# A change to a kernel

A Trainium2 kernel in raw Bass. Each change is traced through the code before it is run; then its result is given, and at the end why.

## The inputs

From the reference program:

~~~python
D_MODEL = 1024
BATCH = 1
SEQ = 512
DEPTH = 2
DEC_BATCH = 8
DEC_SEQ = 4
PAST_LEN = 4096
PAGE_SIZE = 128
N_MIXERS = 2
N_HGRN = (DEPTH + N_MIXERS - 1) // N_MIXERS
N_GDN = DEPTH // N_MIXERS
HGRN_HEADS = 8
HGRN_DK = 128
HGRN_DV = D_MODEL // HGRN_HEADS
HGRN_F = HGRN_HEADS * HGRN_DK
HGRN_IN = 2 * HGRN_F + 2 * D_MODEL
GDN_HEADS = 8
GDN_DK = 128
GDN_DV = 128
GDN_QK = GDN_HEADS * GDN_DK
GDN_V = GDN_HEADS * GDN_DV
GDN_CONV = 4
GDN_CONV_DIM = 2 * GDN_QK + GDN_V
GDN_IN = GDN_CONV_DIM + GDN_V + 2 * GDN_HEADS
D_FF = 4 * D_MODEL
CHUNK = 64
EPS = 1e-6
LB_FLOOR = 1e-30
kernel_name = "hgrn2_gated_deltanet_hybrid_step"
F32 = jnp.float32
_drawn_inputs = setup_inputs
def setup_inputs(seed: int = 0) -> dict:
    key = jax.random.key(seed)
    ks = jax.random.split(key, 20)
    def nrm(k, shape, scale):
        return jax.random.normal(k, shape, F32) * scale
    dt = jnp.exp(jax.random.uniform(ks[15], (N_GDN, GDN_HEADS), F32,
                                    math.log(1e-3), math.log(1e-1)))
    return {
        "x_prompt": nrm(ks[0], (BATCH, SEQ, D_MODEL), 1.0),
        "x_sample": nrm(ks[1], (DEC_BATCH, DEC_SEQ, D_MODEL), 1.0),
        "state_hgrn": nrm(ks[2], (N_HGRN, DEC_BATCH, HGRN_HEADS, HGRN_DK, HGRN_DV), 0.5),
        "state_gdn": nrm(ks[3], (N_GDN, DEC_BATCH, GDN_HEADS, GDN_DK, GDN_DV), 0.1),
        "state_gdn_conv": nrm(ks[4], (N_GDN, DEC_BATCH, GDN_CONV - 1, GDN_CONV_DIM), 1.0),
        "norm_mix": 1.0 + nrm(ks[5], (DEPTH, D_MODEL), 0.02),
        "norm_mlp": 1.0 + nrm(ks[6], (DEPTH, D_MODEL), 0.02),
        "norm_final": 1.0 + nrm(ks[7], (D_MODEL,), 0.02),
        "hgrn_w_in": nrm(ks[8], (N_HGRN, D_MODEL, HGRN_IN), D_MODEL ** -0.5),
        "hgrn_lb": nrm(ks[9], (N_HGRN, HGRN_F), 0.5),
        "hgrn_out_norm": 1.0 + nrm(ks[10], (N_HGRN, HGRN_DV), 0.02),
        "hgrn_w_out": nrm(ks[11], (N_HGRN, D_MODEL, D_MODEL), D_MODEL ** -0.5),
        "gdn_w_in": nrm(ks[12], (N_GDN, D_MODEL, GDN_IN), D_MODEL ** -0.5),
        "gdn_conv_w": nrm(ks[13], (N_GDN, GDN_CONV, GDN_CONV_DIM), GDN_CONV ** -0.5),
        "gdn_A_log": jnp.log(jax.random.uniform(ks[14], (N_GDN, GDN_HEADS), F32, 1.0, 16.0)),
        "gdn_dt_bias": dt + jnp.log(-jnp.expm1(-dt)),
        "gdn_out_norm": 1.0 + nrm(ks[16], (N_GDN, GDN_DV), 0.02),
        "gdn_w_out": nrm(ks[17], (N_GDN, GDN_V, D_MODEL), GDN_V ** -0.5),
        "mlp_w_up": nrm(ks[18], (DEPTH, D_MODEL, D_FF), D_MODEL ** -0.5),
        "mlp_w_down": nrm(ks[19], (DEPTH, D_FF, D_MODEL), D_FF ** -0.5),
    }
def setup_inputs(seed=0):
    import zlib
    import numpy as np
    out = dict(_drawn_inputs(seed))
    spreads = {}
    factors = {'norm_final': 8.191, 'hgrn_out_norm': 2.827, 'gdn_out_norm': 23.871, 'norm_mlp': 2.753}
    for name, (base, spread) in spreads.items():
        noise = np.random.default_rng([zlib.crc32(name.encode()), seed]).standard_normal(out[name].shape)
        drawn = base * np.exp(spread * noise) if base else spread * noise
        out[name] = __import__('jax').numpy.asarray(drawn.astype(out[name].dtype))
    for name, factor in factors.items():
        out[name] = (out[name] * factor).astype(out[name].dtype)
    return out
~~~

## The kernel

This version passes the check below. Parts that the changes do not touch are left out, as marked.

~~~python
from contextlib import ExitStack
import numpy as np
import concourse.bass as bass
from concourse import mybir
F32 = mybir.dt.float32
F32R = mybir.dt.float32r
U8 = mybir.dt.uint8
ALU = mybir.AluOpType
ACT = mybir.ActivationFunctionType
ds = bass.ds
P = 128
D = 1024
KT = D // P
TP = 512
NSEQ, SLEN = 8, 4
TS = NSEQ * SLEN
T = TP + TS
HALF = T // 2
NC = TP // P
H = 8
# ... lines 21 to 26 left out
XW = CONV - 1
SB0 = XW + TP
SROW = XW + SLEN
XPW = SB0 + NSEQ * SROW
YW = XPW - XW
# ... lines 32 to 37 left out
C_W = C_HSEL + H
CU_HALF = len(LEVELS) * (T // 2)
WS_ROWS = 22
# ... lines 41 to 47 stand in the diff
def shape_constants():
    cf = np.zeros((P, C_W), np.float32)
    p = np.arange(P)
# ... lines 51 to 56 left out
    first = np.where(t < TP, t % P == 0, (t - TP) % SLEN == 0)
    cf[:, C_RESET:C_RESET + T] = ~first
# ... lines 59 to 76 left out
        self.sem, self.names, self.at = sem, names, 0
    def did(self, instruction, name):
        assert self.names[self.at % len(self.names)] == name, (self.names[self.at % len(self.names)], name)
        self.at += 1
        instruction.then_inc(self.sem, 1)
    def after(self, name, i):
        return i * len(self.names) + (self.names.index(name) + 1)
def fixed(eng, value):
    return value if isinstance(value, int) else eng.to_reg(value)
def build(nc, x_prompt, x_sample, state_hgrn, state_gdn, state_conv, norm_mix, norm_mlp, norm_final, hgrn_w_in,
          hgrn_lb, hgrn_out_norm, hgrn_w_out, gdn_w_in, gdn_conv_w, gdn_A_log, gdn_dt_bias, gdn_out_norm, gdn_w_out,
          mlp_w_up, mlp_w_down, const_f, const_u, y_prompt, y_sample, hgrn_p, hgrn_s, gdn_p, gdn_s, conv_p, conv_s):
    with ExitStack() as ctx:
# ... lines 90 to 110 left out
        rstd = sb("rstd", [P, T])
# ... lines 112 to 128 left out
        pr = sb("pr", [P, 3, XPW])
        ng = sb("ng", [P, 3, XPW])
# ... lines 131 to 133 left out
        gd = rows(["nQ", "nK", "nV", "work", "G", "beta", "eG", "dec",
# ... lines 135 to 150 left out
        hist = sb("hist", [P, 3, XW * NSEQ])
        cstash = sb("cstash", [P, 3, XW * (NSEQ + 1)])
        cout = sb("cout", [XW * (NSEQ + 1), 3, P])
# ... lines 154 to 157 left out
        rr = ctx.enter_context(nc.psum_tensor("rr", [P, 4, 512], F32))
# ... lines 159 to 162 left out
        unit_out = sem("unit_evacuated")
# ... lines 164 to 173 left out
        VS = dict(
# ... lines 175 to 177 left out
            ha=["cols", "fneg", "fls", "fb", "cd", "nabs", "cmax", "qneg", "qls", "lf", "gneg", "gls", "Q", "K", "scan",
                "bd", "gate"],
            hr=["qe", "kd", "d1", "adiag", "d2", "kl1", "d4", "kl2", "pred1", "d8", "kl4", "pred2", "d16", "kl8", "pred4",
# ... lines 181 to 188 stand in the diff
            up=["s0"] + levels([(f"s{k}", f"lo{k - 1}") for k in range(1, KT)]) + [f"lo{KT - 1}"],
            y=["y"], ys=["y"],
        )
        SS = dict(
            init=["lb1", "lb2", "lb3"],
            norm=[f"sq{k}" for k in range(KT)] + ["ln", "rstd"], normf=[f"sq{k}" for k in range(KT)] + ["ln", "rstd"],
# ... lines 195 to 202 stand in the diff
            y=["e"], ys=["e"],
        )
        TT = dict(
# ... lines 206 to 208 left out
            gp=["cols"],
            ga=["cin", "gb", "bb", "ssk", "kk", "ssq", "qk", "stash", "t0"],
            gr=["x2", "dt2", "tr2", "vT", "x4", "dt4", "tr4", "sks", "x8", "dt8", "tr8", "x16", "dt16", "tr16",
                "srt", "x32", "dt32", "tr32", "svn", "x64", "dt64", "tr64", "os",
# ... lines 213 to 217 left out
        st = {}
# ... lines 219 to 223 left out
        for kind, key in [("init", "init"), ("x", "x"), ("xs", "xs"), ("norm", "n0"), ("norm", "n1"), ("norm", "n2"),
                          ("norm", "n3"), ("normf", "n4"), ("ha", "ha"), ("hr", "hr"), ("gp", "gp"), ("ga", "ga"),
# ... lines 226 to 228 left out
        def halves(ap):
            return ap.rearrange("p (a n) -> p a n", a=2)
# ... lines 231 to 243 left out
        U_AB = U_MLP0 + 2 * KT * NGRP
        U_GIN = U_AB + 1
# ... lines 246 to 317 left out
        def _(pool):
# ... lines 319 to 331 left out
            with pool.Fori(1, U_AB // 4) as n:
# ... lines 333 to 335 left out
            with pool.Fori(U_AB // 4, U_END // 4) as n:
# ... lines 337 to 341 left out
        def _(pe):
            mm = nc.tensor.matmul
            def tiles(U, r, j, hi, lo, k0, k1, k_ready=None):
                u, s = r + (U + j), (U + j) % SPLIT
                if k0 == 0:
                    pe.wait_ge(w_split, u * 2 + 2)
                    pe.wait_ge(unit_out, u + 1)
                for k in range(k0, k1):
# ... lines 350 to 353 left out
                            last = mm(pj[:, s, b, 0:HALF], w[:, s, k, :], v[:, k, b * HALF:(b + 1) * HALF],
                                      start=(k == 0 and a == 0), stop=(k == KT - 1 and a == 2))
                if k1 == KT:
# ... lines 357 to 366 stand in the diff
            def sum_features(bank, src, start=True, stop=True):
                for b in range(2):
                    last = mm(rr[:, bank + b, 0:HALF], ones[:], src[:, b * HALF:(b + 1) * HALF], start=start, stop=stop)
# ... lines 370 to 400 left out
            def hgrn_rec(h, more):
                (v, s, t), va = st["hr"], st["ha"][0]
                Q, K, val, qe, kd, A, KL, vT, kdT = (hg[n] for n in ("Q", "K", "val", "qe", "kd", "A", "KL", "vT", "kdT"))
# ... lines 404 to 416 left out
                pe.wait_ge(va.sem, va.after("K", h))
                pe.wait_ge(st["ha"][1].sem, st["ha"][1].after("ebd", h))
                for c in range(NC):
                    cols = slice(c * P, (c + 1) * P)
# ... lines 421 to 459 left out
                for c in range(NC):
                    cols = slice(c * P, (c + 1) * P)
                    last = mm(rr[:, 1, cols], vT[:, cols], A[:, cols], start=True, stop=(c == 0))
                    if c:
                        last = mm(rr[:, 1, cols], Sp[:, c - 1, :], qe[:, cols], start=False, stop=True)
                t.did(last, "o")
                more(4)
                pe.wait_ge(s.sem, s.after("sq", h))
                t.did(sum_features(2, hg["sq"]), "ss")
            def gdn_pre():
# ... lines 470 to 474 left out
                t.did(tr(rr[0:TS, 3, 0:P], gt4[:, TP:T]), "cols")
# ... lines 476 to 480 left out
            def gdn_prepare(slot, h):
                v, s, t = st["ga"]
                nQ, nK, work = gd["nQ"], gd["nK"], gd["work"]
                if slot == "L1":
                    loaded = fixed(pe, h * 16 + 16)
                    pe.wait_ge(c_in, 16 * N_CONST)
                    pe.wait_ge(cv_in, loaded)
                    for g in range(3):
                        last = tr(rr[:, 3, SVN + g * 32:SVN + g * 32 + XW * NSEQ], cin[:, g, :])
                    t.did(last, "cin")
                if slot in ("L3", "L4"):
                    g, name = (0, "gb") if slot == "L3" else (1, "bb")
                    pe.wait_ge(s.sem, s.after("G" if g else "hist", h))
                    pe.wait_ge(v.sem, v.after("gsel", h))
                    for b in range(2):
# ... lines 496 to 521 stand in the diff
                        last = tr(rr[0:n, 2 + g // 2, g % 2 * P:(g % 2 + 1) * P], cstash[:, g, :])
                    t.did(last, "stash")
            def gdn_first_inverse(h, *bank_left):
                v, s, t = st["ga"]
                Tt = gd["Tt"]
                pe.wait_ge(v.sem, v.after("tt1", h))
                for c in range(NC):
                    cols = slice(c * P, (c + 1) * P)
# ... lines 530 to 545 stand in the diff
                        cols = slice(c * P, (c + 1) * P)
                        last = mm(rr[:, 0, c * 64:(c + 1) * 64], NL[:, cols], first_half(Tm[:, cols], m),
                                  start=True, stop=True)
# ... lines 549 to 552 left out
                    more(2)
                    pe.wait_ge(s.sem, s.after(f"x{m}", h))
                    for c in range(NC):
                        last = mm(rr[:, 0, 256 + c * 64:256 + (c + 1) * 64], Tt[:, c * P:(c + 1) * P],
                                  X[:, c * 64:(c + 1) * 64], start=True, stop=True)
                    if smp:
# ... lines 559 to 565 stand in the diff
                        last = tr(rr[:, 1, cols], Tm[:, cols])
                    if smp:
                        last = tr(rr[0:TS, 0, 0:TS], Tm[0:TS, TP:T])
                    t.did(last, f"tr{m}")
                    if m == 2:
                        pe.wait_ge(va.sem, va.after("gate", h))
                        for c in range(NC):
                            last = tr(rr[:, 2 + c // 2, c % 2 * P:(c % 2 + 1) * P], gd["nV"][:, c * P:(c + 1) * P])
                        t.did(last, "vT")
                    if m == 4:
                        pe.wait_ge(v.sem, v.after("vb", h))
                        if nxt is not None:
                            pe.wait_ge(sa.sem, sa.after("hist", nxt))
                        for c in range(NC):
                            tr(rr[:, 2 + c // 2, c % 2 * P:(c % 2 + 1) * P], K[:, c * P:(c + 1) * P])
                        tr(rr[0:TS, 2, SRT:SRT + P], K[:, TP:T])
                        pe.wait_ge(st_in, h * 16 + 16 * (H + 1))
                        for b in range(NSEQ):
                            last = mm(rr[:, 2, SKS + b * SLEN:SKS + (b + 1) * SLEN], S0[:, b, :],
                                      K[:, TP + b * SLEN:TP + (b + 1) * SLEN], start=True, stop=True)
# ... lines 586 to 588 left out
                    if m == 16:
                        held((v, "sr3", h), *([] if nxt is None else [(sa, "G", nxt)]))
                        t.did(tr(rr[0:TS, 2, SRT:SRT + P], rt[:]), "srt")
                    if m == 32:
                        held((s, "rs", h), *([] if nxt is None else [(sa, "bb", nxt)]))
                        t.did(mm(rr[0:TS, 3, SVN:SVN + P], Tt[0:TS, TP:T], X[0:TS, RS:RS + P], start=True, stop=True), "svn")
                    if m == 64:
                        pe.wait_ge(s.sem, s.after("vns", h))
                        mm(rr[:, 2, OS:OS + TS], X[0:TS, VNS:VNS + P], A[0:TS, TP:T], start=True, stop=False)
                        for b in range(NSEQ):
                            last = mm(rr[:, 2, OS + b * SLEN:OS + (b + 1) * SLEN], S0[:, b, :],
                                      qe[:, TP + b * SLEN:TP + (b + 1) * SLEN], start=False, stop=(b == NSEQ - 1))
                        t.did(last, "os")
                    if nxt is not None:
                        if m == 2:
                            pe.wait_ge(v.sem, v.after("vb", h))
                        gdn_prepare(f"L{n + 1}", nxt)
# ... lines 606 to 616 stand in the diff
                    if c:
                        last = mm(rr[:, 1, cols], Sp[:, c - 1, :], qe[:, cols], start=False, stop=True)
                    if c == NC - 1:
                        t.did(last, "o")
                    if nxt is not None:
                        if c == 0:
                            pe.wait_ge(s.sem, s.after("os", h))
# ... lines 624 to 634 stand in the diff
                t.did(sum_features(2, gd["sq"]), "ss")
            def out_proj(U, key):
                v = st[key][0]
                with pe.Fori(0, 2) as i:
                    for j in range(4):
                        pe.wait_ge(v.sem, v.after("lo", H - 1))
                        unit(U, i * 4, j, oh, ol)
            def mlp(U, nkey, ukey):
                v = st[ukey][0]
                with pe.Fori(0, NGRP) as g:
                    for j in range(KT):
                        unit(U, g * (2 * KT), j, xh, xl, wait_norm(nkey) if j == 0 else None)
                    for j in range(KT):
                        unit(U, g * (2 * KT), KT + j, oh, ol,
# ... lines 649 to 653 left out
            with pe.Fori(0, H - 1) as h:
                hgrn_rec(h, head_projections(U_HIN, h + 1))
# ... lines 656 to 659 left out
            norm("n2")
            unit(U_AB, 0, 0, xh, xl, wait_norm("n2"))
            gdn_pre()
# ... lines 663 to 674 stand in the diff
            norm("n4")
            v, s, t = st["y"]
            for i in range(NC):
# ... lines 678 to 683 left out
            v2, s2, t2 = st["ys"]
            pe.wait_ge(v2.sem, v2.after("y", 0))
# ... lines 686 to 690 left out
        def _(act):
# ... lines 692 to 696 left out
            s.did(f(lbt[:, 3], lbt[:, 3], ACT.Exp), "lb1")
# ... lines 698 to 700 left out
            def norm(key, u_before):
                _, s, t = st[key]
                if u_before is None:
                    act.wait_ge(st["xs"][0].sem, 1)
                else:
                    act.wait_ge(unit_out, unit_done(u_before))
                for k in range(KT):
                    if k >= 2:
                        sem_of(t, f"sum{k - 2}", 0)
                    s.did(f(sq[:, k % 2], xT[:, k], ACT.Square), f"sq{k}")
# ... lines 711 to 719 left out
            def hgrn_prepare(slot, h):
# ... lines 721 to 733 left out
                if slot == 5:
                    sem_of(v, "qneg", h)
                    s.did(f(ng[:, 0, 0:T], ng[:, 0, 0:T], ACT.Exp), "qexp")
                    sem_of(s, "qexp", h)
                    s.did(f(ng[:, 0, 0:T], ng[:, 0, 0:T], ACT.Ln, bias=1.0), "qln")
                if slot == 6:
                    sem_of(v, "qls", h)
# ... lines 741 to 794 left out
            def gdn_pre():
# ... lines 796 to 805 left out
                s.did(f(gt4[64:64 + H], B[0:H, 3], ACT.Exp), "el")
                s.did(f(gt4[96:96 + H], gt4[0:H], ACT.Exp), "eg")
                sem_of(t, "cols", 0)
                f(gcol[:, 0:NC].rearrange("p c (r x) -> p (c r) x", x=H), blocks(rr[:, 2, :], 32)[:, :, 0:H], ACT.Copy)
                s.did(f(blocks(gcol[0:TS, NC], H), blocks(rr[0:TS, 3, 0:P], 32)[:, :, 0:H], ACT.Copy), "cols")
            def sample_rows(slot):
                return blocks(xp[:, slot, SB0:XPW], SROW)
            def put_history(slot, g):
                return f(sample_rows(slot)[:, :, 0:XW], blocks(hist[:, g, :], XW), ACT.Copy)
            def first_tap(name, slot, g, h, past="past"):
                v, s, t = st["ga"]
                sem_of(s, past, h)
                act.wait_ge(unit_out, (h * 4 + (U_GIN + GDN_ORDER.index(g))) + 3)
                f(cstash[:, g, 0:XW], xp[:, slot, TP:TP + XW], ACT.Copy)
                f(blocks(cstash[:, g, XW:], XW), sample_rows(slot)[:, :, SLEN:SROW], ACT.Copy)
                s.did(f(pr[:, slot, 0:YW], xp[:, slot, 0:YW], ACT.Copy, scale=hcw[:, 0, g:g + 1]), name)
            def soft(row, w, exp, ln):
                s = st["ga"][1]
                s.did(f(ng[:, row, 0:w], ng[:, row, 0:w], ACT.Exp), exp[0])
                sem_of(s, *exp)
                s.did(f(ng[:, row, 0:w], ng[:, row, 0:w], ACT.Ln, bias=1.0), ln)
            def norm_scale(row, ln, rn, h):
                s = st["ga"][1]
                s.did(f(halves(row), rr[:, 2:4, 0:HALF], ACT.Ln, bias=epsc[:, 0:1]), ln)
                sem_of(s, ln, h)
                s.did(f(row, row, ACT.Exp, scale=-0.5), rn)
            def gdn_prepare(slot, h):
                v, s, t = st["ga"]
                work, G, dec = gd["work"], gd["G"], gd["dec"]
                if slot == "L1":
                    sem_of(t, "cin", h)
                    last = f(hist[:], rr[:, 3, SVN:SVN + 96].rearrange("p (g x) -> p g x", g=3)[:, :, 0:XW * NSEQ], ACT.Copy)
                    s.did(last, "hist")
                    if not (isinstance(h, int) and h == H - 1):
                        load_conv(h + 1)
                    sem_of(s, "hist", h)
# ... lines 842 to 889 stand in the diff
                    n = XW * (NSEQ + 1)
                    f(cout[:, 0:2].rearrange("r g p -> r (g p)"), rr[0:n, 2, 0:2 * P], ACT.Copy)
                    s.did(f(cout[:, 2], rr[0:n, 3, 0:P], ACT.Copy), "cout")
                    sem_of(s, "cout", h)
# ... lines 894 to 906 stand in the diff
                sem_of(t, "t0", h)
                f(gd["Tm"][:, 0:TP], rr[:, 1, :], ACT.Copy)
                s.did(f(gd["Tm"][0:TS, TP:T], rr[0:TS, 2, 0:TS], ACT.Copy), "tm0")
            def gdn_head(h, nxt):
                v, s, t = st["gr"]
                X, Tt, VN, oo, sqr = (gd[n] for n in ("X", "Tt", "VN", "oo", "sq"))
                act.wait_ge(st_out, h * 32 + 32 * H)
                load_state(state_gdn, h)
                for n, m in enumerate(LEVELS[1:], 1):
                    sem_of(t, f"x{m}", h)
                    last = f(X[:, 0:TP // 2], rr[:, 0, 0:TP // 2], ACT.Copy)
                    if m in SLEVELS:
                        last = f(X[0:TS, TP // 2:T // 2], rr[0:TS, 1, 0:TS // 2], ACT.Copy)
                    s.did(last, f"x{m}")
                    sem_of(t, f"tr{m}", h)
                    last = f(Tt[:, 0:TP], rr[:, 1, :], ACT.Copy)
# ... lines 923 to 938 stand in the diff
                    s.did(f(VN[:, c * P:(c + 1) * P], rr[:, 0, P:2 * P], ACT.Copy), f"vn{c}")
                    if nxt is not None:
                        gdn_prepare(f"C{c}", nxt)
                sem_of(t, "o", h)
                s.did(f(oo[:, 0:TP], rr[:, 1, :], ACT.Copy), "oo")
                sem_of(s, "oo", h)
# ... lines 945 to 951 stand in the diff
                s.did(f(sqr, sqr, ACT.Exp, scale=-0.5), "rn")
                sem_of(v, "sn1", h)
                store_states(gdn_p, gdn_s, h)
                sem_of(v, "og", h)
                s.did(f(oh[:, ds(h, 1)].rearrange("p o n -> p (o n)"), oo, ACT.Copy), "hi")
            def mlp(key):
                v, s, _ = st[key]
                with act.Fori(0, NGRP) as g:
                    for k in range(KT):
                        sem_of(v, f"s{k}", g)
                        s.did(f(oh[:, k], B[:, 2 + k % 2], ACT.Copy), f"hi{k}")
# ... lines 963 to 966 left out
            with act.Fori(0, H - 1) as h:
# ... lines 968 to 972 left out
            norm("n2", U_AB - 1)
            gdn_pre()
# ... lines 975 to 981 stand in the diff
            gdn_head(H - 1, None)
            norm("n3", U_MLP1 - 1)
# ... lines 984 to 986 left out
            for i in range(NC):
# ... lines 988 to 990 left out
                s.did(f(xrow[i % 2].rearrange("p (a n) -> p a n", a=2), rr[:, 2:4, :], ACT.Copy), "e")
                sem_of(s, "e", i)
                act.dma_start(y_prompt[0, i * P:(i + 1) * P, :], xrow[i % 2]).then_inc(y_out[i % 2], 16)
            v2, s2, t2 = st["ys"]
            sem_of(t2, "t", 0)
            act.wait_ge(y_out[0], 16 * (NC // 2))
            s2.did(f(xrow[NC % 2][0:TS].rearrange("p (a n) -> p a n", a=2), rr[0:TS, 2:4, :], ACT.Copy), "e")
# ... lines 998 to 1004 left out
        def _(dve):
# ... lines 1006 to 1010 left out
            def after(steps, name, i):
                dve.wait_ge(steps.sem, steps.after(name, i))
# ... lines 1013 to 1015 left out
            nc.vector.memset(epsc[:], EPS).then_inc(unit_out, 2)
# ... lines 1017 to 1041 left out
            v2, _, t2 = st["xs"]
            after(t2, "t", 0)
            v2.did(cp(xT[:, :, TP:T], rr[:, 2, 0:KT * TS].rearrange("p (k n) -> p k n", n=TS)), "copy")
            def norm(key, wcol, u_before):
# ... lines 1046 to 1048 left out
                else:
                    dve.wait_ge(unit_out, unit_done(u_before))
# ... lines 1051 to 1056 left out
            def computed(U, r, j):
                dve.wait_ge(w_used, r + (U + j + 1))
                return psum_out((U + j) % SPLIT)
# ... lines 1060 to 1090 left out
            def negative_abs(row, w):
                return stt(out=ng[:, row, 0:w], in0=pr[:, row, 0:w], scalar=-1.0, in1=pr[:, row, 0:w], op0=ALU.mult,
                           op1=ALU.min)
            def log_sigmoid(row, w):
                return stt(out=ng[:, row, 0:w], in0=pr[:, row, 0:w], scalar=0.0, in1=ng[:, row, 0:w], op0=ALU.min,
                           op1=ALU.subtract)
            def hgrn_prepare(slot, h):
                v, s, t = st["ha"]
                T1 = xp[:, 0, XW:XW + T]
                def evacuate(j, dst):
                    tt(halves(dst), computed(U_HIN, h * 4, j), halves(rstd[:]), ALU.mult).then_inc(unit_out, 1)
                def evacuated(j):
                    dve.wait_ge(unit_out, h * 4 + (U_HIN + j + 3))
# ... lines 1104 to 1145 left out
            def hgrn_head(h, nxt):
                (v, s, t), (va, sa, ta) = st["hr"], st["ha"]
                Q, K, val, b, eb, qe, kd, dd, KL, A = (hg[n] for n in ("Q", "K", "val", "b", "eb", "qe", "kd", "dd",
# ... lines 1149 to 1175 left out
                for n, m in enumerate(LEVELS):
# ... lines 1177 to 1187 left out
                    if m == 16:
                        after(t, "dS", h)
                        dve.wait_ge(st_in, h * 16 + 16)
                        for c in range(NC):
                            end = c * P + P - 1
# ... lines 1193 to 1211 left out
            def gdn_pre():
# ... lines 1213 to 1215 left out
                tt(halves(b[0]), computed(U_AB, 0, 0)[0:64], halves(rstd[0:64]), ALU.mult).then_inc(unit_out, 1)
                dve.wait_ge(unit_out, unit_done(U_AB))
# ... lines 1218 to 1230 left out
            def gdn_prepare(slot, h):
                v, s, t = st["ga"]
                nQ, nK, nV, work, G, dec = (gd[n] for n in ("nQ", "nK", "nV", "work", "G", "dec"))
                of_head = lambda r: gcol[:, :, H * r:H * (r + 1)][:, :, ds(h, 1)]
                def evacuate(j, row):
                    ps = computed(U_GIN, h * 4, j)
                    cut = TP - HALF
                    tt(xp[:, row, XW:XW + HALF], ps[:, 0], rstd[:, 0:HALF], ALU.mult)
                    tt(xp[:, row, XW + HALF:XW + TP], ps[:, 1, 0:cut], rstd[:, HALF:TP], ALU.mult)
                    tt(blocks(xp[:, row, SB0:XPW], SROW)[:, :, XW:SROW], blocks(ps[:, 1, cut:HALF], SLEN),
                       blocks(rstd[:, TP:T], SLEN), ALU.mult).then_inc(unit_out, 1)
                def convolve(name, tap, row, g):
                    after(s, tap, h)
                    for j in range(1, CONV):
                        if j > 1:
                            after(v, f"{name}{j - 1}", h)
                        v.did(stt(out=pr[:, row, 0:YW], in0=xp[:, row, j:j + YW], scalar=hcw[:, j, g:g + 1],
                                  in1=pr[:, row, 0:YW], op0=ALU.mult, op1=ALU.add), f"{name}{j}")
                    after(v, f"{name}3", h)
                    v.did(negative_abs(row, YW), f"{name}neg")
                def silu(name, row, dst):
                    after(s, f"{name}sig", h)
                    tt(dst[:, 0:TP], pr[:, row, 0:TP], ng[:, row, 0:TP], ALU.mult)
                    v.did(tt(blocks(dst[:, TP:T], SLEN), blocks(pr[:, row, SB0:XPW], SROW)[:, :, 0:SLEN],
                             blocks(ng[:, row, SB0:XPW], SROW)[:, :, 0:SLEN], ALU.mult), f"{name}s")
                def decayed(bank, name):
                    dst = work if name == "kkd" else dec
# ... lines 1258 to 1263 stand in the diff
                       .rearrange("p j g o -> p j (g o)"))
                    v.did(cp(gnext[:], of_head(0).rearrange("p c o -> p (c o)")), "cols")
# ... lines 1266 to 1316 stand in the diff
                    Tt, NL = gd["Tt"], gd["NL"]
                    cp(blocks(Tt[:, 0:TP], P), over_chunks(eye))
                    v.did(cp(Tt[0:TS, TP:T], cf[0:TS, C_EYE:C_EYE + TS]), "tt0")
                    ready = fixed(dve, v.after("tt0", h))
# ... lines 1321 to 1323 left out
                    v.did(pred(second_half(Tt[0:TS, TP:T], 1), blocks(mask[0:TS, 0, 0, TP // 2:T // 2], 1),
                               second_half(NL[0:TS, TP:T], 1)), "tt1")
                if slot == "move":
                    after(v, "qkd", h)
                    tt(blocks(gd["A"][:, 0:TP], P), blocks(dec[:, 0:TP], P), over_chunks(cf[:, C_INCL:C_INCL + P]), ALU.mult)
                    v.did(tt(gd["A"][0:TS, TP:T], dec[0:TS, TP:T], cf[0:TS, C_INCLS:C_INCLS + TS], ALU.mult), "A")
                    after(v, "qn", h)
                    v.did(tt(gd["qe"], nQ, gd["eG"], ALU.mult), "qe")
                    for r in range(4):
                        cp(gcols[:, :, r:r + 1], of_head(r))
                    cp(eGs[:, 0:NC], blocks(gd["eG"][:, 0:TP], P)[:, :, P - 1])
                    cp(eGs[:, NC:], gd["eG"][:, TP:T])
                    v.did(cp(betas[:], gd["beta"][:, TP:T]), "cols2")
# ... lines 1337 to 1339 left out
                if slot == "gate":
                    after(s, "zsig", h)
                    v.did(tt(gd["gate"], pr[:, 2, 0:T], ng[:, 2, 0:T], ALU.mult), "gate")
            def gdn_head(h, nxt):
                (v, s, t), (va, sa, ta) = st["gr"], st["ga"]
                Tm, vT, kdT = gd["Tm"], gd["vT"], gd["kdT"]
                after(va, "nbe", h)
                def turned(dst, col, name):
                    for a in range(2):
# ... lines 1349 to 1354 stand in the diff
                    ready = fixed(dve, t.after(f"dt{m}", h))
                    dve.wait_ge(c_in, 16 * N_CONST)
                    dve.wait_ge(t.sem, ready)
# ... lines 1358 to 1365 left out
                    if m == 4:
# ... lines 1367 to 1371 left out
                        v.did(tt(rt[:], gd["nV"][:, TP:T], rt[:], ALU.subtract), "sr2")
                        after(v, "sr2", h)
                        v.did(tt(rt[:], rt[:], betas[:], ALU.mult), "sr3")
                    if nxt is not None:
                        gdn_prepare(f"L{n}", nxt)
                for c in range(NC):
                    if c:
                        after(t, f"ks{c}", h)
# ... lines 1380 to 1385 left out
                    if c == 0:
                        after(s, "vns", h)
                        after(t, "tr64", h)
                        v.did(apart(gd_vbig, gd["X"][0:TS, VNS:VNS + P]), "vbig")
# ... lines 1390 to 1406 left out
            def out_proj(U):
                with dve.Fori(0, 2) as i:
                    for j in range(4):
                        x = xT[:, ds(i * 4 + j, 1)].rearrange("p o (a n) -> p (o a) n", a=2)
                        tt(x, x, computed(U, i * 4, j), ALU.add).then_inc(unit_out, 1)
            def mlp(U, nkey, key):
                v, s, _ = st[key]
                after(st[nkey][1], "rstd", 0)
                with dve.Fori(0, NGRP) as g:
# ... lines 1416 to 1419 left out
                    for k in range(KT):
                        tt(halves(B[:, k % 2]), computed(U, r, k), halves(rstd[:]), ALU.mult).then_inc(unit_out, 1)
                        dve.wait_ge(unit_out, r + (U + k + 3))
# ... lines 1423 to 1427 left out
                    for k in range(KT):
                        tt(halves(xT[:, k]), halves(xT[:, k]), computed(U, r, KT + k), ALU.add).then_inc(unit_out, 1)
# ... lines 1430 to 1485 left out
~~~

## The check

Each version is built for the chip and then run in the instruction-level simulator with its race detector on. The run must end, and the outputs must be finite and agree with the reference within bounds. A version can fail by a data race, a semaphore race, a deadlock, NaN or inf, wrong values, a read of memory that it has not written, or a refusal by the build. The simulator fills memory that was never written with NaN and refuses most reads of bytes that still belong to an earlier tile.

## Change 1, to the kernel above

~~~diff
--- before.py
+++ after.py
@@ -41,7 +41,7 @@
 HGRN_ORDER = [1, 0, 3, 2]
 GDN_ORDER = [1, 0, 2, 3]
 Q_ROW, K_ROW, V_ROW = 0, 1, 2
-GDN_SLOTS = ["L1", "L2", "L3", "L4", "L5", "L6", "C0", "C1", "C2", "C3"]
+GDN_SLOTS = ["L0", "L1", "L2", "L3", "L4", "L5", "L6", "C0", "C1", "C2", "C3"]
 SKS, OS, SRT = 288, 320, 352
 SVN = 288
 RS, VNS = T // 2, T // 2 + P
@@ -181,8 +181,8 @@
                 "d32", "kl16", "pred8", "S0", "S1", "S2", "S3", "d64", "kl32", "pred16", "vbig", "sdec", "kl64", "pred32",
                 "snew", "pred64", "on", "og", "lo"],
             gp=["x", "neg", "ls", "g", "g2", "scan", "dl"],
-            ga=["cols", "gsel", "k1", "k2", "k3", "kneg", "dec", "kls", "q1", "q2", "q3", "qneg", "ks", "qls", "kn", "kb",
-                "v1", "v2", "v3", "vneg", "qs", "kkd", "vls", "vs", "qn", "nl", "qkd", "zneg", "zls", "tt0", "tt1", "A",
+            ga=["cols", "gsel", "k1", "k2", "k3", "kneg", "kls", "q1", "q2", "q3", "qneg", "dec", "ks", "qls", "kn", "kb",
+                "v1", "v2", "v3", "vneg", "qs", "kkd", "vls", "vs", "qn", "zneg", "qkd", "nl", "zls", "tt0", "tt1", "A",
                 "qe", "cols2", "nbe", "gate"],
             gr=["pred2", "vb", "pred4", "kdt", "kdts", "sr1", "sr2", "sr3", "pred8", "pred16", "pred32", "pred64",
                 "S0", "vbig", "sdec", "r1", "S1", "r2", "S2", "r3", "S3", "sn0", "sn1", "on", "og", "lo"],
@@ -195,8 +195,9 @@
             ha=["fexp", "fln", "kexp", "cexp", "cln", "qexp", "qln", "qsig", "gexp", "gln", "gsig", "ebd"],
             hr=["e1", "e2", "e4", "vT", "kdT", "e8", "kdTs", "e16", "e32", "os", "e64", "oo", "sq", "ln", "rn", "hi"],
             gp=["A", "exp", "ln", "be", "el", "eg", "cols"],
-            ga=["hist", "past", "ktap", "G", "kexp", "kln", "bb", "eG", "qtap", "vhist", "dec", "ksig", "sqk", "qexp", "qln", "lnk",
-                "rnk", "vtap", "qsig", "vexp", "vln", "sqq", "vsig", "lnq", "rnq", "zexp", "zln", "cout", "K", "tm0", "zsig"],
+            ga=["hist", "past", "ktap", "kexp", "kln", "qtap", "G", "vhist", "ksig", "qexp", "qln", "bb", "eG", "dec",
+                "sqk", "lnk", "rnk", "vtap", "qsig", "sqq", "vexp", "vln", "vsig", "lnq", "rnq", "zexp", "zln", "cout",
+                "zsig", "K", "tm0"],
             gr=["x2", "tt2", "x4", "tt4", "x8", "tt8", "x16", "tt16", "rs", "x32", "tt32", "vns", "x64", "tt64", "os",
                 "vn0", "vn1", "vn2", "vn3", "oo", "sq", "ln", "rn", "hi"],
             up=[f"hi{k}" for k in range(KT)],
@@ -357,10 +358,10 @@
                     last.then_inc(w_used, 1)
             def unit(U, r, j, hi, lo, k_ready=None):
                 tiles(U, r, j, hi, lo, 0, KT, k_ready)
-            def head_projections(U, h):
-                done = [0]
+            def head_projections(U, h, first=0, end=4):
+                done = [first * KT]
                 def more(n):
-                    for i in range(done[0], min(done[0] + n, 4 * KT)):
+                    for i in range(done[0], min(done[0] + n, end * KT)):
                         tiles(U, h * 4, i // KT, xh, xl, i % KT, i % KT + 1)
                     done[0] += n
                 return more
@@ -496,26 +497,26 @@
                         last = mm(rr[:, 2 + b, 0:HALF], cf[:, C_IND + g * P:C_IND + (g + 1) * P],
                                   work[:, b * HALF:(b + 1) * HALF], start=True, stop=True)
                     t.did(last, name)
-                if slot == "L6":
+                if slot == "L5":
                     pe.wait_ge(s.sem, s.after("sqk", h))
                     t.did(sum_features(2, work), "ssk")
-                if slot == "C0":
+                if slot == "L6":
                     pe.wait_ge(v.sem, v.after("kb", h))
                     for c in range(NC):
                         cols = slice(c * P, (c + 1) * P)
                         mm(rr[:, 2 + c // 2, c % 2 * P:(c % 2 + 1) * P], nK[:, cols], work[:, cols], start=True, stop=True)
                     t.did(mm(rr[0:TS, 2, 2 * P:2 * P + TS], nK[:, TP:T], work[:, TP:T], start=True, stop=True), "kk")
-                if slot == "C1":
+                if slot == "C0":
                     pe.wait_ge(s.sem, s.after("sqq", h))
                     pe.wait_ge(v.sem, v.after("kkd", h))
                     t.did(sum_features(2, gd["G"]), "ssq")
-                if slot == "C2":
+                if slot == "C1":
                     pe.wait_ge(v.sem, v.after("qn", h))
                     for c in range(NC):
                         cols = slice(c * P, (c + 1) * P)
                         mm(rr[:, 2 + c // 2, c % 2 * P:(c % 2 + 1) * P], nK[:, cols], nQ[:, cols], start=True, stop=True)
                     t.did(mm(rr[0:TS, 3, 2 * P:2 * P + TS], nK[:, TP:T], nQ[:, TP:T], start=True, stop=True), "qk")
-                if slot == "C3":
+                if slot == "C2":
                     held((v, "qkd", h))
                     for g in range(3):
                         n = XW * (NSEQ + 1)
@@ -530,16 +531,15 @@
                     tr(rr[:, 1, cols], Tt[:, cols])
                 held((v, "tt1", h), *bank_left)
                 t.did(tr(rr[0:TS, 2, 0:TS], Tt[0:TS, TP:T]), "t0")
-            def gdn_rec(h, nxt, more):
+            def gdn_rec(h, nxt, more, later):
                 (v, s, t), (va, sa, ta) = st["gr"], st["ga"]
                 K, qe, A, NL, Tm, Tt, X, kdT, vT, VN = (gd[n] for n in ("K", "qe", "A", "NL", "Tm", "Tt", "X", "kdT",
                                                                         "vT", "VN"))
                 for n, m in enumerate(LEVELS[1:]):
                     smp = m in SLEVELS
-                    more(6 if n == 0 else 1)
                     if n == 0:
                         pe.wait_ge(sa.sem, sa.after("tm0", h))
-                        pe.wait_ge(va.sem, va.after("qe", h))
+                        pe.wait_ge(va.sem, va.after("A", h))
                     else:
                         pe.wait_ge(s.sem, s.after(f"tt{LEVELS[n]}", h))
                     for c in range(NC):
@@ -559,7 +559,7 @@
                         last = mm(rr[0:TS, 1, TS // 2:TS], Tt[0:TS, TP:T], X[0:TS, TP // 2:T // 2],
                                   start=True, stop=True)
                     t.did(last, f"dt{m}")
-                    more(2)
+                    more(1)
                     pe.wait_ge(v.sem, v.after(f"pred{m}", h))
                     for c in range(NC):
                         cols = slice(c * P, (c + 1) * P)
@@ -606,11 +606,14 @@
                 pe.wait_ge(s.sem, s.after("tt64", h))
                 for c in range(NC):
                     cols = slice(c * P, (c + 1) * P)
+                    later(1)
                     if c:
                         pe.wait_ge(v.sem, v.after(f"S{c - 1}", h))
                         t.did(mm(rr[:, 0, 0:P], K[:, cols], Sp[:, c - 1, :], start=True, stop=True), f"ks{c}")
+                        later(1)
                         pe.wait_ge(v.sem, v.after(f"r{c}", h))
                     t.did(mm(rr[:, 0, P:2 * P], Tt[:, cols], vT[:, cols], start=True, stop=True), f"vn{c}")
+                    later(1)
                     pe.wait_ge(s.sem, s.after(f"vn{c}", h))
                     t.did(mm(rr[:, 0, 2 * P:3 * P], kdT[:, cols], VN[:, cols], start=True, stop=True), f"dS{c}")
                     last = mm(rr[:, 1, cols], VN[:, cols], A[:, cols], start=True, stop=(c == 0))
@@ -624,11 +627,13 @@
                         gdn_prepare(f"C{c}", nxt)
                 pe.wait_ge(v.sem, v.after("S3", h))
                 t.did(mm(rr[:, 0, :], kdTs[:], gd_vbig[0], start=True, stop=True), "dSs0")
+                later(2)
                 if nxt is not None:
                     pe.wait_ge(s.sem, s.after("oo", h))
                     gdn_first_inverse(nxt, (sa, "cout", nxt))
                 pe.wait_ge(v.sem, v.after("sn0", h))
                 t.did(mm(rr[:, 0, :], kdTs[:], gd_vbig[1], start=True, stop=True), "dSs1")
+                later(3)
                 pe.wait_ge(s.sem, s.after("sq", h))
                 if nxt is not None:
                     pe.wait_ge(sa.sem, sa.after("tm0", nxt))
@@ -663,12 +668,14 @@
             more = head_projections(U_GIN, 0)
             pe.wait_ge(st["gp"][1].sem, st["gp"][1].after("cols", 0))
             for slot in GDN_SLOTS:
-                more(11 if slot == "L1" else 5)
+                more(16 if slot == "L0" else 4)
                 gdn_prepare(slot, 0)
             gdn_first_inverse(0, (st["ga"][1], "cout", 0))
-            with pe.Fori(0, H - 1) as h:
-                gdn_rec(h, h + 1, head_projections(U_GIN, h + 1))
-            gdn_rec(H - 1, None, lambda n: None)
+            head_projections(U_GIN, 1, 0, 2)(2 * KT)
+            with pe.Fori(0, H - 2) as h:
+                gdn_rec(h, h + 1, head_projections(U_GIN, h + 1, 2, 4), head_projections(U_GIN, h + 2, 0, 2))
+            gdn_rec(H - 2, H - 1, head_projections(U_GIN, H - 1, 2, 4), lambda n: None)
+            gdn_rec(H - 1, None, lambda n: None, lambda n: None)
             out_proj(U_GOUT, "gr")
             norm("n3")
             mlp(U_MLP1, "n3", "up1")
@@ -842,48 +849,50 @@
                     for slot_, g in enumerate(GDN_ORDER[0:2]):
                         last = put_history(slot_, g)
                     s.did(last, "past")
-                if slot == "L3":
+                if slot == "L2":
                     sem_of(v, "cols", h)
                     first_tap("ktap", 0, K_ROW, h)
+                if slot == "L3":
+                    sem_of(v, "kneg", h)
+                    soft(0, YW, ("kexp", h), "kln")
+                    first_tap("qtap", 1, Q_ROW, h)
                     sem_of(t, "gb", h)
                     s.did(f(halves(G), rr[:, 2:4, 0:HALF], ACT.Copy), "G")
+                    s.did(put_history(0, V_ROW), "vhist")
                 if slot == "L4":
-                    sem_of(v, "kneg", h)
-                    soft(0, YW, ("kexp", h), "kln")
+                    sem_of(v, "kls", h)
+                    s.did(f(ng[:, 0, 0:YW], ng[:, 0, 0:YW], ACT.Exp), "ksig")
+                    sem_of(v, "qneg", h)
+                    soft(1, YW, ("qexp", h), "qln")
                     sem_of(t, "bb", h)
                     s.did(f(halves(gd["beta"]), rr[:, 2:4, 0:HALF], ACT.Copy), "bb")
                     sem_of(s, "G", h)
                     s.did(f(gd["eG"], G, ACT.Exp), "eG")
-                    first_tap("qtap", 1, Q_ROW, h)
-                    s.did(put_history(0, V_ROW), "vhist")
-                if slot == "L5":
                     sem_of(v, "dec", h)
                     f(dec[:, 0:TP], dec[:, 0:TP], ACT.Exp)
                     s.did(f(dec[0:TS, TP:T], dec[0:TS, TP:T], ACT.Exp), "dec")
-                    sem_of(v, "kls", h)
-                    s.did(f(ng[:, 0, 0:YW], ng[:, 0, 0:YW], ACT.Exp), "ksig")
-                if slot == "L6":
                     sem_of(v, "ks", h)
                     s.did(f(work, gd["nK"], ACT.Square), "sqk")
-                    soft(1, YW, ("qexp", h), "qln")
+                if slot == "L5":
                     sem_of(t, "ssk", h)
                     norm_scale(work, "lnk", "rnk", h)
                     first_tap("vtap", 0, V_ROW, h, "vhist")
-                if slot == "C0":
                     sem_of(v, "qls", h)
                     s.did(f(ng[:, 1, 0:YW], ng[:, 1, 0:YW], ACT.Exp), "qsig")
+                if slot == "L6":
+                    sem_of(v, "qs", h)
+                    s.did(f(G, gd["nQ"], ACT.Square), "sqq")
                     sem_of(v, "vneg", h)
                     soft(0, YW, ("vexp", h), "vln")
-                if slot == "C1":
-                    sem_of(v, "qs", h)
-                    s.did(f(G, gd["nQ"], ACT.Square), "sqq")
+                if slot == "C0":
                     sem_of(v, "vls", h)
                     s.did(f(ng[:, 0, 0:YW], ng[:, 0, 0:YW], ACT.Exp), "vsig")
                     sem_of(t, "ssq", h)
                     norm_scale(G, "lnq", "rnq", h)
-                if slot == "C3":
+                if slot == "C1":
                     sem_of(v, "zneg", h)
                     soft(2, T, ("zexp", h), "zln")
+                if slot == "C2":
                     sem_of(t, "stash", h)
                     if not isinstance(h, int) or h > 0:
                         act.wait_ge(cv_out, h * 32)
@@ -894,13 +903,11 @@
                     for dst, r0, n in ((conv_p, 0, XW), (conv_s, XW, XW * NSEQ)):
                         d = dst[0].rearrange("b j (g h p) -> (b j) g h p", g=3, h=H)[:, :, ds(h, 1), :]
                         act.dma_start(d.rearrange("r g o p -> r g (o p)"), cout[r0:r0 + n]).then_inc(cv_out, 16)
+                    sem_of(v, "zls", h)
+                    s.did(f(ng[:, 2, 0:T], ng[:, 2, 0:T], ACT.Exp), "zsig")
             def load_conv(h):
                 src = state_conv[0].rearrange("b j (g h p) -> (b j) g h p", g=3, h=H)
                 act.dma_start(cin[:], src[:, :, ds(h, 1), :].rearrange("r g o p -> r g (o p)")).then_inc(cv_in, 16)
-            def gdn_sigmoid_z(h):
-                v, s, t = st["ga"]
-                sem_of(v, "zls", h)
-                s.did(f(ng[:, 2, 0:T], ng[:, 2, 0:T], ACT.Exp), "zsig")
             def gdn_first_inverse(h):
                 v, s, t = st["ga"]
                 s.did(f(gd["K"], gd["nK"], ACT.Copy), "K")
@@ -923,16 +930,18 @@
                     if m in SLEVELS:
                         last = f(Tt[0:TS, TP:T], rr[0:TS, 0, 0:TS], ACT.Copy)
                     s.did(last, f"tt{m}")
-                    if m == 32:
-                        sem_of(t, "svn", h)
-                        s.did(f(X[0:TS, VNS:VNS + P], rr[0:TS, 3, SVN:SVN + P], ACT.Copy), "vns")
                     if nxt is not None:
                         gdn_prepare(f"L{n}", nxt)
                     if m == 16:
                         sem_of(t, "srt", h)
                         s.did(f(X[0:TS, RS:RS + P], rr[0:TS, 2, SRT:SRT + P], ACT.Copy), "rs")
+                    if m == 32:
+                        sem_of(t, "svn", h)
+                        s.did(f(X[0:TS, VNS:VNS + P], rr[0:TS, 3, SVN:SVN + P], ACT.Copy), "vns")
                     if m == 64:
                         sem_of(t, "os", h)
+                        if nxt is not None:
+                            sem_of(st["ga"][2], "kk", nxt)
                         s.did(f(oo[:, TP:T], rr[:, 2, OS:OS + TS], ACT.Copy), "os")
                 for c in range(NC):
                     sem_of(t, f"vn{c}", h)
@@ -945,7 +954,6 @@
                 s.did(f(sqr, oo, ACT.Square), "sq")
                 if nxt is not None:
                     gdn_first_inverse(nxt)
-                    gdn_sigmoid_z(nxt)
                 sem_of(t, "ss", h)
                 s.did(f(halves(sqr), rr[:, 2:4, 0:HALF], ACT.Ln, bias=epsc[:, 0:1], scale=1.0 / P), "ln")
                 sem_of(s, "ln", h)
@@ -975,7 +983,6 @@
             for slot in GDN_SLOTS:
                 gdn_prepare(slot, 0)
             gdn_first_inverse(0)
-            gdn_sigmoid_z(0)
             with act.Fori(0, H - 2) as h:
                 gdn_head(h, h + 1)
             gdn_head(H - 2, H - 1)
@@ -1258,6 +1265,9 @@
                     tt(dst[:, 0:TP].rearrange("p (a n) -> p a n", a=2), rr[:, 2:4, 0:2 * P],
                        dec[:, 0:TP].rearrange("p (a n) -> p a n", a=2), ALU.mult)
                     v.did(tt(dst[0:TS, TP:T], rr[0:TS, bank, 2 * P:2 * P + TS], dec[0:TS, TP:T], ALU.mult), name)
+                if slot == "L0":
+                    evacuate(0, 0)
+                    evacuate(1, 1)
                 if slot == "L1":
                     cp(hc[:, 4:5], cf[:, ds(h + C_HSEL, 1)])
                     cp(hcw[:], cw[:].rearrange("p j (g x) -> p j g x", g=3)[:, :, :, ds(h, 1)]
@@ -1266,51 +1276,47 @@
                     after(v, "cols", h)
                     v.did(ts(work, gt4[:], hc[:, 4:5], None, ALU.mult), "gsel")
                 if slot == "L2":
-                    evacuate(0, 0)
+                    convolve("k", "ktap", 0, K_ROW)
                 if slot == "L3":
-                    evacuate(1, 1)
-                    convolve("k", "ktap", 0, K_ROW)
+                    after(s, "kln", h)
+                    v.did(log_sigmoid(0, YW), "kls")
+                    convolve("q", "qtap", 1, Q_ROW)
                 if slot == "L4":
                     after(s, "G", h)
                     for c in range(NC):
                         cols = slice(c * P, (c + 1) * P)
                         ts(dec[:, cols], G[:, cols], gnext[:, c:c + 1], 0.0, ALU.subtract, ALU.min)
                     v.did(ts(dec[0:TS, TP:T], G[0:TS, TP:T], gnext[0:TS, NC:NC + 1], 0.0, ALU.subtract, ALU.min), "dec")
-                    after(s, "kln", h)
-                    v.did(log_sigmoid(0, YW), "kls")
-                if slot == "L5":
-                    convolve("q", "qtap", 1, Q_ROW)
                     silu("k", 0, nK)
-                    evacuate(2, 0)
-                if slot == "L6":
                     after(s, "qln", h)
                     v.did(log_sigmoid(1, YW), "qls")
+                    evacuate(2, 0)
+                if slot == "L5":
                     after(s, "rnk", h)
                     after(v, "ks", h)
                     v.did(tt(nK, nK, work, ALU.mult), "kn")
                     after(v, "kn", h)
                     v.did(tt(work, nK, gd["beta"], ALU.mult), "kb")
                     convolve("v", "vtap", 0, V_ROW)
-                if slot == "C0":
                     silu("q", 1, nQ)
+                if slot == "L6":
                     after(t, "kk", h)
                     decayed(2, "kkd")
                     after(s, "vln", h)
                     v.did(log_sigmoid(0, YW), "vls")
-                if slot == "C1":
+                if slot == "C0":
                     silu("v", 0, nV)
                     after(s, "rnq", h)
                     v.did(stt(out=nQ, in0=nQ, scalar=float(P) ** -0.5, in1=G, op0=ALU.mult, op1=ALU.mult), "qn")
+                    tt(halves(pr[:, 2, 0:T]), computed(U_GIN, h * 4, 3), halves(rstd[:]), ALU.mult).then_inc(unit_out, 1)
+                    dve.wait_ge(unit_out, h * 4 + (U_GIN + 3 + 3))
+                    v.did(negative_abs(2, T), "zneg")
+                if slot == "C1":
+                    after(t, "qk", h)
+                    decayed(3, "qkd")
                     after(v, "kkd", h)
                     tt(blocks(gd["NL"][:, 0:TP], P), blocks(work[:, 0:TP], P), over_chunks(cf[:, C_NSTR:C_NSTR + P]), ALU.mult)
                     v.did(tt(gd["NL"][0:TS, TP:T], work[0:TS, TP:T], cf[0:TS, C_NSTRS:C_NSTRS + TS], ALU.mult), "nl")
-                if slot == "C2":
-                    after(t, "qk", h)
-                    decayed(3, "qkd")
-                    tt(halves(pr[:, 2, 0:T]), computed(U_GIN, h * 4, 3), halves(rstd[:]), ALU.mult).then_inc(unit_out, 1)
-                    dve.wait_ge(unit_out, h * 4 + (U_GIN + 3 + 3))
-                    v.did(negative_abs(2, T), "zneg")
-                if slot == "C3":
                     after(s, "zln", h)
                     v.did(log_sigmoid(2, T), "zls")
                 if slot == "inverse":
@@ -1349,6 +1355,8 @@
                         last = tt(blocks(dst[:, a * 2 * P:(a + 1) * 2 * P], P), blocks(rr[:, 2 + a, 0:2 * P], P),
                                   gcols[:, 2 * a:2 * a + 2, col:col + 1].broadcast_to([P, 2, P]), ALU.mult)
                     v.did(last, name)
+                if nxt is not None:
+                    gdn_prepare("L0", nxt)
                 for n, m in enumerate(LEVELS[1:], 1):
                     if n == 1:
                         after(sa, "tm0", h)
~~~

### Trace

1. Hunks, in the diff's order.
- `GDN_SLOTS`: gains "L0".
- `ga` lists for DVE and ACT: reordered. The PE list is unchanged.
- `head_projections`: takes a unit range `first..end`.
- PE `gdn_prepare`: ssk, kk, ssq, qk and stash each move one slot earlier (PSUM banks 2 and 3).
- `gdn_rec`: takes `later`; first `more` call dropped; "qe" wait becomes "A"; `more(2)` becomes `more(1)`; `later` calls added.
- PE prologue and head loop: head h+2's units 0 and 1 are issued during head h.
- ACT slots: rearranged; "zsig" moves to C2; "vns" follows L5; "os" gains a wait on "kk".
- DVE slots: rearranged; L0 evacuates units 0 and 1 at the start of `gdn_head`.

2. Do the names come in list order, as `did` asserts?
- ACT emits: hist, past / ktap / kexp, kln, qtap, G, vhist / ksig, qexp, qln, bb, eG, dec, sqk / lnk, rnk, vtap, qsig / sqq, vexp, vln / vsig, lnq, rnq / zexp, zln / cout, zsig / K, tm0. This equals the new list.
- DVE emits: cols, gsel / k1–k3, kneg / kls, q1–q3, qneg / dec, ks, qls / kn, kb, v1–v3, vneg, qs / kkd, vls / vs, qn, zneg / qkd, nl, zls / tt0. This also matches.
- PE keeps cin, gb, bb, ssk, kk, ssq, qk, stash, t0.
- In `gr`, ACT gives x16, tt16, rs, x32, tt32, vns, x64, which is the unchanged list.

3. Are all projection units issued, in order, and early enough?
- Prologue: 16 tiles at L0 and 4 per slot after it, so all 32 are out by L4. Head 1's units 0 and 1 (16 tiles) follow.
- `more` covers units 2 and 3, 16 tiles. The printed calls give 2 + 1 per level over six levels, 18, capped at 16.
- `later` gives 2 at c=0, then 3 at each of c=1..3, which is 11; `later(2)` and `later(3)` bring it to 16. The sequence stays consecutive through head 7, whose units 2 and 3 come from `gdn_rec(H - 2, H - 1, ...)`.

4. Can a unit's start wait for ever? `pe.wait_ge(unit_out, u + 1)` with the initial 2 requires unit u-2 to be evacuated.
- Units 2 and 3 of nxt need units 0 and 1, which L0 evacuates at the head of `gdn_head`.
- Unit 0 of h+2 needs unit 2, evacuated in DVE L4.
- Unit 1 starts at the 9th `later` tile, the first at c=3, and needs unit 3, evacuated in DVE C0. C0 needs rnq, which follows PE's ssq at c=0.
- DVE L4's `evacuate(2, 0)` needs unit 2's 8 tiles; 9 are issued by m=8, before L4 at m=16.
- L0 for h=1 needs units finished by `later(3)` in head 0, which waits only on sn0 and earlier steps. No cycle closes.

5. Do the slot waits form a cycle?
- m=8: ACT does kln and qtap before waiting on gb; DVE L3 needs only those two.
- m=16: ACT does ksig and qln before bb and dec; DVE does dec, then ks, then qls. PE's bb needs G from L3.
- m=32: PE svn needs rs and bb; ssk then needs sqk from ACT L4; ACT gives rnk, vtap and qsig, which DVE L5 takes.
- m=64: PE os needs vns, which ACT issues after L5; kk needs kb from DVE L5; ACT os needs kk.
- C0: ssq needs sqq (ACT L6) and kkd (DVE L6). C1: zln needs zneg from C0.
Each edge points to earlier work.

6. SBUF reuse.
- `xp` rows 0 and 1 are overwritten by L0. Their last readers are the v and q convolutions, both on DVE, which has waited on its own v3 and q3; ACT's stash copies precede vtap and qtap, which DVE has waited on.
- "past" for the next head is written after ACT has waited on vneg. "vhist" follows ACT's wait on "kneg".
- `pr[:, 0]` for vtap: ACT has waited on ks. For the next ktap: it has waited on zneg, counted after vs.
- `G` overwritten by sqq: ACT has waited on dec, and its wait on its own lnk counts past eG.
- `work` overwritten by sqk: PE's last read is bb, which ACT has waited on.
- `dec` read by kkd: DVE's rnk wait counts past ACT's "dec".
- `pr[:, 2]` and `ng[:, 2]` are rewritten in C0; the gate step that reads them is DVE's own, and DVE's wait on the next head's cols counts past it. Its call site is not printed, but its position in the list is unchanged.

7. The weaker "A" wait: is `qe` still ready for PE? At m=2 the line `pe.wait_ge(va.sem, va.after("gate", h))` covers qe and cols2, and qe is first used at m=64. NL and tt1 count before A.

8. Banks 2 and 3, PE writes against reads.
- svn sits at columns 288 and up in bank 3, beyond ssk's 0..271, so its bytes survive. ACT reads it after waiting on ssk, and PE touches bank 3 again only at kk, after os, which waits on vns. That wait also puts ACT's lnk read before PE's os.
- kk uses columns 0..287 of bank 2, and os uses 288..319. kk's `start=True` clears bits in bank 2, but the os accumulation has already ended.
- ACT's read of os waits on kk, so no PE write overlaps it. PE's next bank-2 write, ssq, follows `s.after("os", h)` and kkd.
- qk waits on qn (after lnq's read). stash is held on qkd, and t0 on cout.

9. Does the os read collide with another reader? After kk, ACT reads bank 2 for os while DVE's `decayed(2, "kkd")` reads columns of the same bank. Both wait on kk and neither waits on the other, so overlap is possible. The Trainium skill's PSUM page counts two engines reading one bank and quadrant together as a collision on hardware. The bytes are disjoint and neither access writes PSUM, so there is no conventional data race. The printed lines do not show whether the simulator reports a read against a read. This one stays open.

10. "vns" moved behind L5 could starve a reader: DVE's `after(s, "vns", h)` comes only at c=0, and PE's at m=64. Both lie after ACT's L5, so this closes.

11. Weighing. Order lists, unit counts, waits and buffer reuse hold. The riskiest new access is ACT's os read from bank 2 beside kk. Against PE it is closed by `sem_of(st["ga"][2], "kk", nxt)` and by PE's "os" wait. Against DVE's concurrent read only a bank-conflict report could fail it, and no value would be disturbed by ordering. The forecast is a pass, with a bank conflict as the main alternative.

Verdict before the run: it passes the check (chance of passing: 68 in 100).

### Result

The version failed with a data race.

~~~text
PsumBankConflict: PSUM bank conflict (core 0): Activation READ(rr) and the earlier DVE READ(rr) both use PSUM bank 6, partitions 0-31, and nothing orders them: the earlier instruction is DVE instruction #932 and engine Activation is only synchronized with DVE instructions through #930.
Prior Instruction I-7540 : DVE TensorTensor out=[dt.float32@ws_set+2144:[[11968, 32], [1, 32]]] in=[dt.float32@rr_set+1280:[[2048, 32], [1, 32]], dt.float32@ws_set+4320:[[11968, 32], [1, 32]]] op=AluOpType.mult  update:S[vector_ga]++1
Current Instruction I-6098 : ACT Activation wait:S[tensor_ga]>=R[Activation_tmp_6095] out=[dt.float32@ws_set+10848:[[11968, 128], [1, 32]]] in=[dt.float32@rr_set+1344:[[2048, 128], [1, 32]], 0, 1, 0] func=ActivationFunctionType.Copy  update:S[scalar_gr]++1
  Fi
~~~

## Trying a fix

Step 9 found this. Offset 1280 is `decayed(2, "kkd")`'s sample read, DVE #932; 1344 is Activation's `OS` read. Activation's synchronization through #930 reaches `pred64`, the DVE instruction before the two reads of `decayed`, by its wait on PE's `tr64`. The `OS` read must follow `kkd`, which itself waits on `kk`, so it replaces the `kk` wait.

~~~diff
--- before.py
+++ after.py
@@ -942,5 +942,5 @@
                         sem_of(t, "os", h)
                         if nxt is not None:
-                            sem_of(st["ga"][2], "kk", nxt)
+                            sem_of(st["ga"][0], "kkd", nxt)
                         s.did(f(oo[:, TP:T], rr[:, 2, OS:OS + TS], ACT.Copy), "os")
                 for c in range(NC):
~~~

The `kkd` count comes after both reads in `decayed`, so Activation cannot touch bank 2 beside them, and it also covers PE's `kk`. DVE reaches `kkd` from `kk` and earlier steps, before `vln` and without `os`; PE's `ssq` already needs both, so no cycle forms. The next DVE read of that bank follows `qk`, after PE's `os` wait. A hidden fault in the rearranged slots remains the main risk, and a pass is the likelier outcome. Chance of passing: 77 in 100.

The patched version passed the check.

The run confirms that waiting for `kkd` orders the reported reads, and no further fault showed; the patched version was not run on a chip. The patch cures the fault, since `kkd` is counted by the second read in `decayed(2, "kkd")`. It gives up the overlap of Activation's `OS` copy, and of what follows it on Activation, with those reads, and keeps the rest of change 1.

## Why change 1 failed

Two engines that use one PSUM bank and quadrant with nothing to order them can conflict, two reads and disjoint columns included, by the message and the Trainium skill's PSUM page. Before the change PE issued `kk` in C0, after `pe.wait_ge(s.sem, s.after("os", h))`, so DVE's read followed the os copy. Moving it to L6 lost that order. A chip run where the two reads overlap would be harmed (not run).

The trace in hindsight. Step 9 reached the exact pair and noted that "neither waits on the other". It then set the pair apart because there is "no conventional data race", and left the place open. The PSUM page that the step cites already counts two reads as a collision, so the unordered pair was reason enough to forecast a failure.

Step 11 added that "no value would be disturbed by ordering". The same page contradicts this: colliding reads mostly return wrong data.

Step 8 rightly closed the PE side, but the kk wait that it relied on orders the os read against PE only, not against DVE. Step 8 also misplaced os: columns 288..319 are those of `SKS`, while `OS` is 320, so os uses 320..351; these are still disjoint from kk's 0..287. Comparing PE's old C0 order with the new L6 order would have shown which protection went. The recounted tile numbers in steps 3 and 4 hold: 18 capped at 16, 11 + 5 = 16, and the 9th `later` tile at c=3.

To carry over. When a change moves a PSUM producer to an earlier slot, check every pair of accesses by different engines to that bank and quadrant, reads against reads included: one must be ordered after the other, by a direct wait or through a third engine. A shared wait on the producer does not order its two readers against each other, and disjoint columns do not make them safe.
